# A change to a kernel

A Trainium2 kernel in raw Bass. Each change is traced through the code before it is run; then its result is given, and at the end why.

## The inputs

From the reference program:

~~~python
D_MODEL = 1024
BATCH = 1
SEQ = 1024
DEPTH = 1
CTX_LEN = 256
GRID_W = 64
MIX_WIDTH = D_MODEL
HY_WIDTH = MIX_WIDTH // 2
HG_WIDTH = MIX_WIDTH - HY_WIDTH
HG_HEADS = 4
HG_HEAD_DIM = HG_WIDTH // HG_HEADS
HY_ORDER = 2
HY_SHORT = 3
HY_BANDS = 16
HY_POS_DIM = 2 * HY_BANDS + 1
HY_FILTER_HIDDEN = 64
HY_DECAY_TARGET = 1e-2
HY_FAST_DECAY = 0.3
HY_SLOW_DECAY = 1.5
HY_WINDOW_SHIFT = 0.05
CHUNK = 64
N_EXPERTS = 16
CAPACITY_FACTOR = 2
EXPERT_FF = 2 * D_MODEL
IN_COLS = 3 * HY_WIDTH + 5 * HG_WIDTH
EPS = 1e-6
DEPTH_2 = 2
MIX_W = D_MODEL
FOURIER_W = MIX_W // 4
FOURIER_GROUPS = 4
FOURIER_GD = FOURIER_W // FOURIER_GROUPS
POOL_W = MIX_W // 4
POOL_WINDOWS = (2, 4, 8, 16)
POOL_GD = POOL_W // len(POOL_WINDOWS)
ATTN_W = MIX_W - FOURIER_W - POOL_W
QK_DIM = 64
V_DIM = 2 * QK_DIM
N_HEADS = ATTN_W // V_DIM
QK_W = N_HEADS * 2 * QK_DIM
Q_BLOCK = 128
ROPE_THETA = 10000.0
A_OFF = 0
B_OFF = A_OFF + FOURIER_W
Q_OFF = B_OFF + POOL_W
K_OFF = Q_OFF + QK_W
def setup_inputs(seed=0):
    out = dict(first_inputs(seed))
    for name, value in second_inputs(seed + 1).items():
        if name != "x":
            out[name + "_2"] = value
    return out
def setup_inputs(seed=0):
    import zlib
    import numpy as np
    out = dict(_drawn_inputs(seed))
    spreads = {}
    factors = {'ctx': 8.0,
     'c_ctx': 8.0,
     'hy_conv_b': 5.138,
     'hy_pos_b1': 3.801,
     'hy_freq1': 8.0,
     'hy_pos_b2': 3.218,
     'hy_freq2': 8.0,
     'hy_norm_g': 5.101,
     'hg_lb': 5.534,
     'hg_norm_g': 7.145,
     'norm2_g': 4.88,
     'ctx_2': 2.706,
     'norm_g_2': 4.217,
     'qk_norm_g_2': 8.0,
     'lam_vecs_2': 8.0,
     'subln_g_2': 7.177}
    for name, (base, spread) in spreads.items():
        noise = np.random.default_rng([zlib.crc32(name.encode()), seed]).standard_normal(out[name].shape)
        drawn = base * np.exp(spread * noise) if base else spread * noise
        out[name] = jnp.asarray(drawn.astype(out[name].dtype))
    for name, factor in factors.items():
        out[name] = (out[name] * factor).astype(out[name].dtype)
    return out
~~~

## The kernel

This version passes the check below. Parts that the changes do not touch are left out, as marked.

~~~python
import math
from contextlib import ExitStack, contextmanager
import concourse.bass as bass
import numpy as np
from concourse import mybir
F32 = mybir.dt.float32
F32R = mybir.dt.float32r
BF16 = mybir.dt.bfloat16
U32 = mybir.dt.uint32
ALU = mybir.AluOpType
ACT = mybir.ActivationFunctionType
AX = mybir.AxisListType.X
P = 128
D = 1024
KD = D // P
# ... lines 16 to 20 left out
BANK = 512
GRID = 64
# ... lines 23 to 25 left out
LEVELS = 7
HFF = 64
# ... lines 28 to 44 left out
        self.sem, self.n = sem, 0
# ... lines 46 to 51 left out
        self.sem, self.base = sem, 0
    def at(self, k):
        return self.base + 16 * k
    def close(self, k):
        self.base += 16 * k
class Core:
    def __init__(self, nc, io, tap):
        self.nc, self.io, self.tap = nc, io, tap
# ... lines 60 to 64 left out
        self.load = [Lane(self.sem(f"load_done_{i}")) for i in range(12)]
        self.store = [Lane(self.sem(f"store_done_{i}")) for i in range(8)]
        self.hstore = [Lane(self.sem(f"store_done_hw_{i}")) for i in range(8)]
    def sem(self, name):
        return self.stack.enter_context(self.nc.semaphore(name))
    def stored(self, eng, lanes):
        for lane in lanes:
            eng.wait_ge(lane.sem, lane.at(0))
    def dram(self, name, shape, dt=F32):
        kind = "ExternalOutput" if self.tap and name in self.tap else "Internal"
        return self.nc.dram_tensor(name, shape, dt, kind=kind).ap()
    def keep(self, name, shape, dt=F32):
        return self.stack.enter_context(self.nc.sbuf_tensor(name, shape, dt))
class Stage:
    def __init__(self, core, name):
        self.core, self.nc, self.name = core, core.nc, name
# ... lines 81 to 85 left out
    def sb(self, name, shape, dt=F32):
        return self.stack.enter_context(self.nc.sbuf_tensor(f"{self.name}_{name}", shape, dt))
# ... lines 88 to 90 left out
    def sem(self, name):
        core = self.core
        s = core.zeroed_sems.pop() if core.zeroed_sems else core.sem(f"stage_{core.n_stage_sems}_{self.name}_{name}")
        core.n_stage_sems += 1
        core.used_sems.append(s)
        return s
# ... lines 97 to 100 left out
        core = self.core
        mine, core.used_sems = core.used_sems, []
# ... lines 103 to 111 left out
VEC_A = [("c", 8), ("c_ctx", 8), ("c_2", 8), ("c_ctx_2", 8), ("norm1_g", 8), ("norm2_g", 8),
         ("norm_g_2", 16), ("hy_norm_g", 4), ("hg_norm_g", 1), ("hy_conv_w", 36), ("hy_conv_b", 12)]
VEC_B = [("hg_lb", 16), ("pool_scale_2", 4), ("subln_g_2", 2), ("ada_b", 48)]
VEC_C = [("hy_pos_b1", 1), ("hy_freq1", 1), ("hy_pos_b2", 1), ("hy_freq2", 1)]
class Parts:
    def __init__(self, st, name, shape):
        self.high, self.low = st.sb(name + "_high", shape, F32R), st.sb(name + "_low", shape, F32R)
# ... lines 119 to 121 left out
    nc.tensor.matmul(out, lhs[0], rhs[0], start=start, stop=False)
    nc.tensor.matmul(out, lhs[0], rhs[1], start=False, stop=False)
    return nc.tensor.matmul(out, lhs[1], rhs[0], start=False, stop=stop)
def offsets(vec):
    at, n = {}, 0
    for name, k in vec:
# ... lines 128 to 139 stand in the diff
        self.ss, self.rms = core.hy_rms[:, 0:2], core.hy_rms[:, 2:4]
        self.rooted = st.sem("first_rooted")
    def root_of(self, act, t):
        lane, count = self.lanes[t]
        act.wait_ge(lane.sem, lane.at(count))
        self.core.act(act, self.nc.scalar.activation(self.junk, self.x[t], ACT.Square, accum_out=self.ss[:, t:t + 1]))
        self.nc.scalar.activation(self.rms[:, t:t + 1], self.ss[:, t:t + 1], ACT.Sqrt, bias=self.core.eps[:, 0:1],
                                  scale=1.0 / D).then_inc(self.rooted, 1)
    def scale_by_root(self, dve, t):
        dve.wait_ge(self.rooted, t + 1)
        self.core.dve(dve, self.nc.vector.reciprocal(self.rms[:, t:t + 1], self.rms[:, t:t + 1]))
        self.core.dve(dve, self.nc.vector.tensor_scalar(self.x[t], self.x[t], self.rms[:, t:t + 1], None, ALU.mult))
def stage_mods(core, ahead_w, ahead_x, x):
    nc, io = core.nc, core.io
    groups = [("ada_w", 0, g) for g in range(4)]
# ... lines 155 to 162 stand in the diff
        w = [Parts(st, f"w{i}", [P, KD, BANK]) for i in range(RP)]
        lbmax, lbd = st.sb("lbmax", [P, 8]), st.sb("lbd", [P, 2, 8])
        lbe, lbs = st.sb("lbe", [P, 2, 8]), st.sb("lbs", [P, 8])
# ... lines 166 to 210 stand in the diff
                        last = nc.tensor.transpose(bank[1][:, o:o + 2], rows[i][:, s * P:(s + 1) * P],
                                                   core.ident[0:2, 0:2])
                    last.then_inc(turned, 1)
                for i in range(len(groups)):
                    for k in range(KD):
                        if k % (KD // 2) == 0:
                            pe.wait_ge(low, 1 + 2 * i + k // (KD // 2) + 1)
                        last = product(nc, bank[2 + i][0:2, :], silu[:, k:k + 9:8],
                                       w[i % RP][:, k, :], k == 0, k == KD - 1)
                    last.then_inc(w_used, 1)
                    if i:
                        to_columns(i - 1)
# ... lines 223 to 238 stand in the diff
                for t in range(2):
                    front.root_of(act, t)
# ... lines 241 to 254 stand in the diff
                core.dve(dve, nc.vector.tensor_tensor(core.lb[:, 0, :], lbe[:, 0, :], lbs[:, :], ALU.mult))
                core.dve(dve, nc.vector.tensor_tensor(core.lb[:, 1, :], lbe[:, 1, :], lbs[:, :], ALU.mult))
                dve.wait_ge(silu_done, 1)
                nc.vector.tensor_tensor(silu.low[:, :], silu_all[:, :], silu.high[:, :].bitcast(F32),
                                        ALU.subtract).then_inc(low, 1)
                def add_bias(i):
                    c = slice(i * BANK, (i + 1) * BANK)
                    dve.wait_ge(w_used, i + 1)
                    nc.vector.tensor_tensor(rows[i][:, :], bank[2 + i][0:2, :], bias[:, c], ALU.add
                                            ).then_inc(bias_added, 1)
                dve.wait_ge(biases, 16)
                for i in range(len(groups)):
                    for s, c in enumerate(halves):
# ... lines 268 to 274 left out
                add_bias(len(groups) - 1)
                dve.wait_ge(turned, len(groups))
                step(nc.vector.tensor_copy(core.mod1[:, 0:16, :], bank[1][:, 0:32].rearrange("p (c v) -> p c v", v=2)))
                for out, m, c0, v, g in (
                        (core.sc[0], core.mod1, 8, 0, AT_A["norm1_g"]), (core.sc[1], core.mod1, 8, 1, AT_A["norm1_g"])):
# ... lines 280 to 286 stand in the diff
    l, g = LATE[i]
    return core.io["w_mod_2"][l, k0 * P:k1 * P, g * BANK:(g + 1) * BANK].rearrange("(k p) n -> p k n", p=P)
def late_rows(core, i):
    l, g = LATE[i]
    return core.mod_rows[1 + l][:, g * BANK:(g + 1) * BANK]
def late_product(core, out, raw, k):
    return core.nc.tensor.matmul(out, core.silu[:, 16 + k:16 + k + 9:8], raw, start=(k == 0), stop=(k == KD - 1))
class Vectors:
    FIRST, STEPS, SLOTS, DONE = 10, 4, 4, 6
    COLS, ROWS = (6, 7, 8, 9), (4, 5, 10, 11)
    def __init__(self, core, st, whole, x, junk):
        self.core, self.nc = core, core.nc
        self.jobs = [("col", g) for g in self.COLS] + [("row", g) for g in self.ROWS] + [("late", i) for i in range(LATE_EARLY)]
        self.N, self.NC, self.NR = len(self.jobs), len(self.COLS), len(self.ROWS)
        self.raw = [st.sb(f"vec{i}", [P, KD // 2, BANK]) for i in range(self.SLOTS)]
# ... lines 302 to 304 left out
        self.bias = [x[1 + r // 2][0:2, r % 2 * BANK:(r % 2 + 1) * BANK] for r in range(4)]
        self.bias_of = [(x[1 + i][0:2, 0:D], self.ROWS[2 * i]) for i in range(2)]
        self.loaded = [st.dma_sem(f"vec_loaded{i}") for i in range(self.SLOTS)]
        (self.half_used, self.summed, self.finished, self.biased, self.copied, self.picks, self.biases) = (
            st.sem(k) for k in ("vec_half_used", "vec_summed", "vec_finished", "vec_biased", "vec_copied", "vec_picks", "vec_biases"))
# ... lines 310 to 316 left out
        j, half = divmod(h, 2)
# ... lines 318 to 322 left out
        src = (late_weights(self.core, g, k, k + KD // 2) if kind == "late" else
               self.core.io["ada_w"][0, k * P:(k + KD // 2) * P, g * BANK:(g + 1) * BANK].rearrange("(k p) n -> p k n", p=P))
        pool.dma_start(self.raw[h % self.SLOTS][:, :, :], src).then_inc(self.loaded[h % self.SLOTS], 16)
    def load_biases(self, sp):
        for to, g in self.bias_of:
            sp.dma_start(to, self.core.io["ada_b"][0][g * BANK:(g + 2) * BANK].partition_broadcast(2)).then_inc(self.biases, 16)
    def add(self, dve, q):
        j, c = divmod(q, self.STEPS)
        kind, _ = self.jobs[j]
# ... lines 332 to 353 left out
        kind, _ = self.jobs[j]
# ... lines 355 to 374 left out
    def columns(self, dve):
        core, c0 = self.core, 4 * self.COLS[0]
# ... lines 377 to 386 left out
    def add_bias(self, dve, j):
        r = j - self.NC
        dve.wait_ge(self.finished, j + 1)
        if r == 0:
            dve.wait_ge(self.biases, 32)
        self.reuse_row(dve, r)
        self.nc.vector.tensor_tensor(self.rows[r % 2], self.row_bank[r % 2][0:2, :], self.bias[r], ALU.add).then_inc(self.biased, 1)
# ... lines 394 to 411 left out
    def close(self):
        for r in range(2):
            self.kept[r].close((self.N - self.NC) // 2)
# ... lines 415 to 417 left out
        self.core, self.nc = core, core.nc
        self.N = len(LATE) - LATE_MID
        self.raw = [t.rearrange("p (k n) -> p k n", n=BANK) for t in x]
        self.acc = [[t[:, v * BANK:(v + 1) * BANK] for v in range(2)] for t in whole]
        self.rows = [t[0:2, 0:BANK] for t in spent]
        self.bank = banks
        self.high, self.low = ([t[:, 4 * v:4 * v + 4, :].rearrange("p h t -> p (h t)") for v in range(2)] for t in staged)
# ... lines 425 to 476 left out
        to = self.bank[j % 2][0:2, :]
# ... lines 478 to 496 left out
class Waves:
    LOAD, LAYER, BEND, WRAP, SINE, KEEP = 10, (12, 17), (13, 18), (14, 19), (15, 20), 22
    def __init__(self, core, st, x):
        self.core, self.nc = core, core.nc
# ... lines 501 to 505 left out
        io = self.core.io
# ... lines 507 to 535 left out
    def keep(self, sp):
        sp.wait_ge(self.sines, 2)
        sp.dma_start(self.core.hy_wave, self.wave).then_inc(self.kept, 16)
class LateMods:
    RING, ROWS, N = 2, 2, LATE_MID
    def __init__(self, core, st, rows):
        self.core, self.nc = core, core.nc
        self.raw = [st.sb(f"raw{i}", [P, KD, BANK]) for i in range(self.RING)]
        self.rows = rows
        self.bank = st.banks(2)
        self.done, self.copied = (core.sem(f"late_{k}") for k in ("product", "rows_copied"))
        self.lane, self.kept = core.load[9:9 + self.RING], core.hstore[0:self.ROWS]
    def load(self, sp, j):
        if j >= self.RING:
            sp.wait_ge(self.done, j - self.RING + 1)
        sp.dma_start(self.raw[j % self.RING][:, :, :], late_weights(self.core, LATE_EARLY + j, 0, KD)
                     ).then_inc(self.lane[j % self.RING].sem, 16)
    def products(self, pe, j, k0=0, k1=KD):
        if k0 == 0:
            if j >= 2:
                pe.wait_ge(self.copied, j - 1)
            pe.wait_ge(self.lane[j % self.RING].sem, self.lane[j % self.RING].at(j // self.RING + 1))
# ... lines 558 to 573 left out
    def close(self):
        for r in range(self.RING):
            self.lane[r].close(len(range(r, self.N - LATE_EARLY, self.RING)))
        for r in range(self.ROWS):
            self.kept[r].close(len(range(r, self.N - LATE_EARLY, self.ROWS)))
def stage_front(core, name, segs, order, groups, rope=None, space=None, late=None, given=None, follow=False, mod=None,
                ahead=None, filter_inputs=None, vectors=False):
    nc, io = core.nc, core.io
    tiles = [None] * (NT + NC_)
    for src, sc, sh, t0 in segs:
# ... lines 584 to 588 left out
    N, G = len(jobs), len(groups)
    first, final = {}, {}
    for i, (g, _) in enumerate(jobs):
# ... lines 592 to 607 left out
    with Stage(core, name) as st:
# ... lines 609 to 630 left out
        bank = st.banks(8)
        (rms_done, xn_done, turned, out_a, out_v, split, done, copied_a, copied_v, high, low, w_free) = (
            st.sem(k) for k in ("rms", "xn", "turned", "out_a", "out_v", "split", "product", "copied_a", "copied_v",
                                "high", "low", "w_free"))
# ... lines 635 to 655 left out
        if late is not None:
            cols = core.mod2[late]
# ... lines 658 to 670 left out
        def x_loaded(eng, t):
            lane, count = x_lane(t)
            eng.wait_ge(lane.sem, lane.at(count))
# ... lines 674 to 685 left out
        with st.block() as block:
            @block.sync
            def _(sp):
# ... lines 689 to 698 left out
                if space:
                    sp.dma_start(gain1, io["final_g"].partition_broadcast(P)).then_inc(gain1_loaded, 16)
                for t in range(2, 4):
                    load_x(t)
                if R:
# ... lines 704 to 706 left out
                    sp.dma_start(gain[:, :, :], rope.partition_broadcast(P)).then_inc(inputs, 16)
# ... lines 708 to 767 left out
            def _(pool):
# ... lines 769 to 806 left out
                def keep(t):
                    pool.wait_ge(rescaled, t - FIRST + 1)
                    pool.dma_start(core.x2[(t - FIRST) * P:(t - FIRST + 1) * P, :], x2[t % 2]).then_inc(core.store[t % 2].sem, 16)
# ... lines 810 to 834 left out
            def _(act):
                def measure_first(t):
# ... lines 837 to 840 left out
                    nc.scalar.activation(rms1[:, t:t + 1], ss1[:, t:t + 1], ACT.Sqrt, bias=core.eps[:, 0:1],
                                         scale=1.0 / D).then_inc(rooted1, 1)
                def measure(t):
# ... lines 844 to 850 left out
                    nc.scalar.activation(rms[:, t:t + 1], ss[:, t:t + 1], ACT.Sqrt, bias=core.eps[:, 0:1],
                                         scale=1.0 / D).then_inc(rms_done, 1)
# ... lines 853 to 949 left out
            def _(pe):
# ... lines 951 to 997 left out
                for i in range(-2, N + 4):
                    if i == -2 and late is not None:
                        pe.wait_ge(mod_whole, 1)
                        nc.tensor.transpose(bank[3][:, 0:48], mod_row, core.ident[0:48, 0:48]).then_inc(mod_turned, 1)
# ... lines 1002 to 1160 left out
HY_RAW, HY_EARLY = 2, 3
# ... lines 1162 to 1165 left out
        self.raw = [rest[:, i * SEQ:(i + 1) * SEQ] for i in range(HY_RAW)]
# ... lines 1167 to 1175 left out
def load_hyena_raw(core, sp, i):
    raw, lane = hyena_raw(core, i)
# ... lines 1178 to 1180 left out
    nc, raw = core.nc, hyena_raw(core, i)[0]
# ... lines 1182 to 1187 left out
    half = SEQ // 2
# ... lines 1189 to 1194 left out
def stage_filter(core, name="filter"):
    nc, io = core.nc, core.io
# ... lines 1197 to 1208 left out
    with Stage(core, name) as st:
# ... lines 1210 to 1221 left out
        half = [st.sb(f"even_odd{i}", [P, HY]) for i in range(2)]
# ... lines 1223 to 1226 left out
        bank = st.banks(8)
# ... lines 1228 to 1232 left out
        core.hyena_start = start = HyenaStart(core)
# ... lines 1234 to 1241 left out
        with st.block() as block:
# ... lines 1243 to 1432 left out
            def _(dve):
# ... lines 1434 to 1503 left out
                for q in range(4, 2 * NQ):
# ... lines 1505 to 1519 left out
                    if c is not None:
                        lane = core.load[c % HY_RAW]
# ... lines 1522 to 1533 left out
class HgrnHead:
    def __init__(self, region):
        flat = lambda a, n: region[:, a:a + n]
# ... lines 1537 to 1545 left out
    for to, s in ((r0, d), (c, 1 - d)):
# ... lines 1547 to 1551 left out
    for to, s in ((r0, d), (c, 1 - d)):
# ... lines 1553 to 1556 left out
    return nc.scalar.activation(z, z, ACT.Identity, bias=lb0, scale=lb1)
# ... lines 1558 to 1563 left out
def stage_hyena(core, name="hyena"):
    nc, io = core.nc, core.io
    CH, TH = HY // P, SEQ // 2
    HB, FT, UN = BANK // 2, TH // P, 2 * TH // P
    RAW, RSP = 3, 2
    HELPED = range(CH + 2, 3 * CH)
    with Stage(core, name) as st:
# ... lines 1571 to 1575 left out
        at = [0]
# ... lines 1577 to 1591 left out
        bank = st.banks(8)
# ... lines 1593 to 1620 left out
        with st.block() as block:
            @block.sync
            def _(sp):
# ... lines 1624 to 1626 left out
                for i in range(HY_EARLY + 1, 3 * CH):
                    if i in tables:
                        src, dst, loaded = tables[i]
# ... lines 1630 to 1641 left out
            def _(pool):
                for o in range(2):
# ... lines 1644 to 1654 left out
                    for f in range(FT):
                        F, Q = o * FT + f, o * (FT - 1) + f
# ... lines 1657 to 1679 left out
            def _(act):
# ... lines 1681 to 1708 left out
                def side_term(i, r):
                    w0, b0 = AT_A["hy_conv_w"], AT_A["hy_conv_b"]
                    if r == 0:
                        lane, count = raw_lane(i)
# ... lines 1713 to 1903 left out
            def _(dve):
                step = lambda ins: core.dve(dve, ins)
                def conv(i):
                    lane, count = raw_lane(i)
# ... lines 1908 to 1926 left out
                def sum_products(o, f):
                    n, F = UN * o + 2 * f, o * FT + f
                    a, b, e = slots(o, f)
                    lane, t = core.load[4 + F % RSP], term[F % 2]
# ... lines 1931 to 2045 left out
def stage_hgrn(core, name="hgrn"):
    nc, io = core.nc, core.io
    H, TL, UT = HG_HEADS, NT + NC_, NT // 2
# ... lines 2049 to 2051 left out
    NSB = -(-2 * STEPS // SB)
    PAIRS, RING = NT // 2, 4
# ... lines 2054 to 2058 left out
        core.out_raw = out_st.sb("raw", [P, 4, BANK])[:, :, :]
        core.out_y = tuple(out_st.sb(k, [P, 4, P], F32R)[:, :, :] for k in ("y_high", "y_low"))
        core.out_split = split_high[:, :, :], out_st.sb("split_low", [P, 4, BANK], F32R)[:, :, :]
    with Stage(core, name) as st:
# ... lines 2063 to 2072 left out
        C = [head.c] + [st.sb(f"c{i}", [P, 2 * TOK])[:, :] for i in (1, 2)]
        tree = st.sb("tree", [P, 3 * TOK])[:, :]
        st.sb("gap1", [P, 32])
        core.out_w = st.sb("out_w", [P, 4, BANK])
# ... lines 2077 to 2079 left out
        core.out_first = out_o, out_g
        core.out_hyena = head.out_hyena.rearrange("p (k t) -> p k t", t=P)
        core.out_early, core.out_piece = st.dma_sem("out_early"), st.dma_sem("out_piece")
        bank = st.banks(8)
# ... lines 2084 to 2098 left out
        def final(h, d, array, t):
            flat = now(h, LEVELS) if t % 2 == (d + array) % 2 else C[h % 3]
# ... lines 2101 to 2117 left out
        with st.block() as block:
# ... lines 2119 to 2169 left out
            def _(act):
# ... lines 2171 to 2210 left out
                def block_copy(h, half, j):
# ... lines 2212 to 2214 left out
                    width = 1 << j
# ... lines 2216 to 2295 left out
            def _(pe):
# ... lines 2297 to 2346 left out
                def state(h, k):
# ... lines 2348 to 2352 left out
                    if before >= 0 and not (h == H - 1 and k == 1):
                        h0, k0 = divmod(before, NSB)
# ... lines 2355 to 2505 left out
def stage_mix_norm(core, raw, yo, hT, logits, name="mixout"):
    nc, io = core.nc, core.io
    H = HG_HEADS
    WP = 4
    RY, RX = 3, 4
    with Stage(core, name) as st:
# ... lines 2512 to 2522 left out
        w1_high, _, w1_low = piece("w1_high"), piece("split_high"), piece("w1_low")
# ... lines 2524 to 2530 left out
        bank = st.banks(7)
        routing, routed, hyena_rest = st.sem("routing"), st.sem("routed"), st.sem("hyena_rest")
        hyena, gain, rooted, silu, gated, turned, placed, done, added, w_high, w_low, y_high, y_low = (
# ... lines 2534 to 2791 left out
        which, part = divmod(r, 2)
        w = core.io["exp_w3" if which else "exp_w1"][0][e]
        src = w[part * BANK:(part + 1) * BANK, side * D:(side + 1) * D]
    else:
        q = i - 2 * FG
        src = core.io["exp_w2"][0][e][q * BANK:(q + 1) * BANK, :]
    sp.dma_start(raw[n % len(raw)][:, :].rearrange("p (k n) -> p k n", n=D), src.rearrange("(k p) n -> p k n", p=P)
                 ).then_inc(core.load[n % len(raw)].sem, 16)
def stage_router(core, scores, raw, late, first, name="router"):
    nc, io = core.nc, core.io
# ... lines 2802 to 2815 left out
        bank = st.banks(4)
# ... lines 2817 to 2993 left out
def stage_moe(core, raw, yo, first, late, follow, following_x, name="moe"):
    nc, io = core.nc, core.io
    RW, RP = len(raw), 3
    with Stage(core, name) as st:
# ... lines 2998 to 3000 left out
        bank = st.banks(8)
# ... lines 3002 to 3004 left out
        high, low, xplaced = first.high, first.low, first.xplaced
# ... lines 3006 to 3010 left out
        core.last_scatter = last_scatter
        (gain, w_used, silu, hidden, hturn, hhigh, hplaced, yout) = (
            st.sem(k) for k in ("gain", "w_used", "silu", "hidden",
                                "h_turned", "h_high", "h_placed", "y_out"))
# ... lines 3015 to 3017 left out
        with st.block() as block:
            @block.sync
            def _(sp):
                sp.dma_start(g2, core.mod_rows[0][0, 5 * D:6 * D].partition_broadcast(P)).then_inc(gain, 16)
# ... lines 3022 to 3059 left out
            def _(pe):
# ... lines 3061 to 3070 left out
                def up_piece(e, i):
# ... lines 3072 to 3074 left out
                    if part == 0 and n:
                        if which:
                            pe.wait_ge(hidden, 2 * n)
                        else:
                            pe.wait_ge(silu, 2 * n)
# ... lines 3080 to 3086 left out
                    last.then_inc(w_used, 1)
# ... lines 3088 to 3097 left out
                def down(e, q):
# ... lines 3099 to 3110 left out
                    last.then_inc(w_used, 1)
# ... lines 3112 to 3130 left out
            def _(act):
                def split_high(u):
# ... lines 3133 to 3135 left out
                    if u >= RP:
                        act.wait_ge(w_used, u - RP + 1)
# ... lines 3138 to 3156 left out
                for e in range(E):
                    for i in range(UNITS):
# ... lines 3159 to 3162 left out
                        if i == 1 or i == 5:
                            act.wait_ge(w_used, e * UNITS + i + 1)
                            for f in range(i // 4 * 2, i // 4 * 2 + 2):
# ... lines 3166 to 3170 left out
                                nc.scalar.activation(sa[n % 2][:, :], bank[n % 2][:, :], ACT.Silu).then_inc(silu, 1)
# ... lines 3172 to 3176 left out
            def _(dve):
# ... lines 3178 to 3190 left out
                def result(e):
                    dve.wait_ge(w_used, (e + 1) * UNITS)
# ... lines 3193 to 3201 left out
                for e in range(E):
                    for i in range(UNITS):
# ... lines 3204 to 3206 left out
                        if i == 3 or i == 7:
                            dve.wait_ge(w_used, e * UNITS + i + 1)
                            for f in range(i // 4 * 2, i // 4 * 2 + 2):
                                n = e * FG + f
                                dve.wait_ge(silu, n + 1)
# ... lines 3212 to 3225 left out
def load_first_head(core, sp):
    for m in range(2):
        for dst, src in zip(core.head_parts, (core.q_parts, core.k_high, core.k_low)):
            sp.dma_start(dst[:, m, :].bitcast(F32), src[m, :, :]).then_inc(core.load[2 + m].sem, 16)
    sp.dma_start(core.head_v[:, :, :], core.v_tok[:, 0:P].rearrange("(t p) c -> p t c", p=P)).then_inc(core.load[0].sem, 16)
def stage_attend(core, l, tiles_q, y_att, ahead, name):
    nc, io = core.nc, core.io
    TL = NT + NC_
    items = [(h, t, 0 if t < NT else NT, TL) for h in range(HEADS2) for t in tiles_q]
    N = len(items)
    LAG, PAIR = 3, 2
    groups = [(h, h * len(tiles_q) + t) for h in range(HEADS2) for t in range(0, len(tiles_q), PAIR)]
# ... lines 3238 to 3249 left out
    with Stage(core, name) as st:
# ... lines 3251 to 3260 left out
        scored, bounded, exped, inverted, scaled, mixed, turned, placed, odone, ocopied, vectors, lsum, lexp, lam = (
# ... lines 3262 to 3264 left out
        with st.block() as block:
            @block.sync
            def _(sp):
                def load_head(h):
                    if h >= 2:
                        sp.wait_ge(scored, 2 * (h - 1) * nq)
                    for m in range(2):
                        lane = core.load[2 + 2 * (h % 2) + m]
                        for dst, src in ((q_parts, core.q_parts), (k_high, core.k_high), (k_low, core.k_low)):
                            sp.dma_start(dst[h % 2][:, m, :].bitcast(F32), src[2 * h + m, :, :]).then_inc(lane.sem, 16)
                core.stored(sp, core.hstore[0:8])
                sp.dma_start(lv[:, :, :], io["lam_vecs_2"][l].partition_broadcast(P)).then_inc(vectors, 16)
                for h in range(HEADS2):
# ... lines 3278 to 3284 left out
                    if h == 1:
                        for dst, src, lane in ahead:
                            sp.dma_start(dst, src).then_inc(core.load[lane].sem, 16)
            @block.tensor
            def _(pe):
                def score(i, m):
                    h, t, k0, k1 = items[i]
                    hb, tok = h % 2, slice(t * P, (t + 1) * P)
                    if i % nq == 0:
                        lane = core.load[2 + 2 * hb + m]
                        pe.wait_ge(lane.sem, lane.at(3 * (h // 2 + 1)))
# ... lines 3296 to 3316 left out
                def values(i, s):
# ... lines 3318 to 3322 left out
                    k0, n = items[i0][2], blocks(i0)
# ... lines 3324 to 3344 left out
            def _(act):
                def exps(i, m):
# ... lines 3347 to 3350 left out
                    nc.scalar.activation(p[i % (LAG + 1)][m][:, 0:n], scores[m][:, 0:n], ACT.Exp,
                                         bias=nb[:, i, m:m + 1], accum_out=sums[:, i, m:m + 1]).then_inc(exped, 1)
# ... lines 3353 to 3383 left out
            def _(dve):
# ... lines 3385 to 3395 left out
                def lam_products():
                    dve.wait_ge(vectors, 16)
# ... lines 3398 to 3428 left out
def load_out_weights(core, sp, l, raw, p, to=None):
    half, part = divmod(p, 2)
# ... lines 3431 to 3433 left out
def stage_mix2(core, l, segs, a, tab, first_u, y_att, y_mix, raw, name):
    nc, io = core.nc, core.io
    TL = sum(n for _, n in segs)
    W = TL * P
    RQ = 4
    with Stage(core, name) as st:
        eo = [st.sb(f"eo{i}", [P, 2, QUARTER]) for i in range(2)]
        tabc = [st.sb(f"tabc{i}", [P, NC_, CTX]) for i in range(2)]
        F = [[st.sb(f"f{cs}{c}", [P, W]) for c in range(2)] for cs in range(2)]
# ... lines 3443 to 3455 left out
        bank = st.banks(8)
        loaded_u = [st.dma_sem(f"loaded_u{i}") for i in range(len(u))]
        edges_loaded, padded, combined = st.sem("edges_loaded"), st.sem("padded"), st.sem("combined")
        (ones_set, small, zeroed, ctx_tables, mdone, mcopied, fdone, fcopied, pool_done, normed,
         silu, rooted, inverted, squared, summed, spread, product_done, placed) = (st.sem(k) for k in (
# ... lines 3461 to 3465 left out
        cols = [(c, min(BANK, W - c)) for c in range(0, W, BANK)]
# ... lines 3467 to 3474 left out
        with st.block() as block:
            @block.sync
            def _(sp):
# ... lines 3478 to 3497 left out
                for pos in range(2, KD):
                    k = gates[pos]
                    if pos >= 3:
                        was = pos - 3
                        sp.wait_ge(normed if was < 4 else placed, (was % 4 + 1) * len(cols))
# ... lines 3503 to 3594 left out
            def _(act):
                def open_gate(pos):
                    g = gate[pos % 3][:, :]
                    act.wait_ge(core.load[pos % 3].sem, core.load[pos % 3].at(pos // 3 + 1))
                    nc.scalar.activation(g, g, ACT.Silu).then_inc(silu, 1)
# ... lines 3600 to 3634 left out
            def _(dve):
# ... lines 3636 to 3641 left out
                def norm(m):
                    hd, (c0, n) = m // len(cols), cols[m % len(cols)]
                    dve.wait_ge(spread, m + 1)
                    dve.wait_ge(silu, hd + 1)
# ... lines 3646 to 3687 left out
                for i, (kind, c, c0, n) in enumerate(pjobs):
                    k = 2 * kind + c
                    dve.wait_ge(product_done, i + 1)
                    dve.wait_ge(silu, 4 + k + 1)
# ... lines 3692 to 3704 left out
def stage_out2(core, l, halves, raw, space, rows, following, following_x, name):
    nc, io = core.nc, core.io
    n_tiles = len(rows)
    WP = 4
    RY = 3
    with Stage(core, name) as st:
# ... lines 3711 to 3722 left out
        bank = st.banks(8)
        gates, done, scaled, added, w_high, w_low, y_high, y_low = (st.sem(k) for k in (
            "gates", "product", "scaled", "added", "w_high", "w_low", "y_high", "y_low"))
        with st.block() as block:
            @block.sync
            def _(sp):
# ... lines 3729 to 3734 left out
                sp.dma_start(gate_bias[:, :], io["b_mod_2"][l, 2 * D:3 * D].partition_broadcast(P)).then_inc(gates, 16)
# ... lines 3736 to 3747 left out
            pieces = [(p, s) for p in range(WP) for s in range(2 if p else 4)]
# ... lines 3749 to 3815 left out
            def _(pool):
                def low(t):
                    for j in range(2):
                        pool.wait_ge(y_high, 2 * t + j + 1)
                        c = slice(4 * j, 4 * j + 4)
                        nc.gpsimd.tensor_tensor(y[t % RY].low[:, c, :], halves[j][:, :, t * P:(t + 1) * P],
                                                y[t % RY].high[:, c, :].bitcast(F32), ALU.subtract).then_inc(y_low, 1)
                low(0)
                for t, (_, dst, _) in enumerate(rows):
# ... lines 3825 to 3827 left out
                    pool.dma_start(dst, out[t % 3][:, :]).then_inc(core.store[t % 3].sem, 16)
# ... lines 3829 to 3831 left out
            core.load[3 + j].close(1 + j)
        for j in range(3):
            core.load[j].close(len(range(j, n_tiles, 3)))
            core.store[j].close(len(range(j, n_tiles, 3)))
def build_program(nc, io, out, tap=None, upto=99):
# ... lines 3837 to 3844 stand in the diff
        core.sc = [core.keep(f"sc{i}", [P, 8]) for i in range(7)]
        core.eps, core.silu = core.keep("eps", [P, 1]), core.keep("silu", [P, 32])
        core.head0 = core.keep("head0", [P, 2, HG_HEADS])
        core.hy_gain = core.keep("hy_gain", [P, 2, HY // P])
        core.hy_rms, core.hy_rstd = core.keep("hy_rms", [P, NT]), core.keep("hy_rstd", [P, NT])
        core.moe_idx, core.moe_gate = core.keep("moe_idx", [P, E], U32), core.keep("moe_gate", [P, E])
        core.mod_rows = [core.dram("mod_rows1", [2, 48 * P]), core.dram("mod_rows2", [2, 24 * P]),
                         core.dram("mod_rows3", [2, 24 * P])]
# ... lines 3853 to 3855 left out
def run_first(core, out):
    io = core.io
    core.hy_wave = core.dram("hy_wave", [HFF, SEQ])
    with Stage(core, "first") as st:
        raw, x = st.sb("raw", [P, KD, BANK]), [st.sb(f"x{i}", [P, D]) for i in range(4)]
# ... lines 3861 to 3867 left out
def run_first_projection(core, given):
    io = core.io
    win, (wave, w0, w1, skips) = given
    core.filter_in = win, wave, [w[:, :].rearrange("p (s c) -> p s c", s=2) for w in (w0, w1)], [
        skips[:, o * HY:(o + 1) * HY] for o in range(2)]
    def filter_inputs(sp):
# ... lines 3874 to 3879 left out
        for o in range(2):
            sp.dma_start(core.filter_in[3][o], io["hy_bias"][0][o].partition_broadcast(P)).then_inc(core.load[10].sem, 16)
        sp.dma_start(win[:, :, :], io["t_window"].rearrange("(j p) c -> p j c", p=P)).then_inc(core.load[11].sem, 16)
    core.proj_t = core.dram("proj_t", [24 * P, TOK])
    core.vg = core.dram("vg", [TOK, 2 * BANK])
    m = core.mod1
    groups = []
    for src, dst, tiles in ((4, 0, NT + NC_), (7, 1, NT)):
# ... lines 3888 to 3890 left out
    for src, dst, ctx in ((0, 0, False), (1, 1, False), (2, 2, False), (3, 3, False), (5, 4, True), (6, 5, True)):
# ... lines 3892 to 3901 left out
    core.spectra = core.dram("spectra", [2, 2, SEQ, HY])
    stage_filter(core)
def run_hyena(core, out):
    core.mix_t = core.dram("mix_t", [D, SEQ])
    stage_hyena(core)
def run_hgrn(core, out):
    core.hg_o = core.dram("hg_o", [SEQ, HG_HEADS * P])
# ... lines 3909 to 3917 left out
        self.gathered, self.xturn, self.xwhole, self.xplaced, self.high, self.low = (
            core.sem("moe_" + k) for k in ("gathered", "x_turned", "x_whole", "x_placed", "high", "low"))
# ... lines 3920 to 3922 left out
def run_moe(core, out):
# ... lines 3924 to 3931 left out
    with Stage(core, "moe_w") as sw:
# ... lines 3933 to 3942 left out
        def vectors(sp):
# ... lines 3944 to 3972 left out
def load_mod_rows(core, sp, l, to):
    row, bias = to
# ... lines 3975 to 3978 left out
def run_second_front(core, l, space=None, given=None, ahead=None, mod=None):
# ... lines 3980 to 3995 left out
    groups = [(w[:, 3 * BANK:4 * BANK], [("tok", t, 0, BANK, core.v_tok[t * P:(t + 1) * P, :]) for t in order])]
# ... lines 3997 to 4009 left out
def run_second(core, out, l):
# ... lines 4011 to 4019 left out
    TL = NT + nctx
    with Stage(core, name + "_y") as sy:
# ... lines 4022 to 4036 left out
        dst = (core.x3, core.ctx3) if l == 0 else (out[0], None)
# ... lines 4038 to 4055 left out
def tables():
# ... lines 4057 to 4097 left out
    rows, cols = np.arange(SEQ) // GRID, np.arange(SEQ) % GRID
# ... lines 4099 to 4101 left out
    t["t_rope_sin"] = np.concatenate([-np.sin(ar), np.sin(ar), -np.sin(ac), np.sin(ac)], axis=1)
    for n, c_name, s_name, f in ((SEQ, "t_tok_cos", "t_tok_sin", 1.0), (CTX, "t_ctx_cos", "t_ctx_sin", 2.0)):
        turn = np.outer(np.arange(n), np.arange(n)) % n * (2 * math.pi / n)
        t[c_name], t[s_name] = f * np.cos(turn), f * np.sin(turn)
# ... lines 4106 to 4108 left out
    turn = np.outer(np.arange(64), np.arange(64)) % 64 * (2 * math.pi / 64)
    t["t_dim_cos"] = np.kron(np.eye(2), np.cos(turn)) / 256
    t["t_dim_sin"] = np.kron(np.eye(2), np.sin(turn)) / 256
    pos_ = np.concatenate([np.arange(EDGE), SEQ - EDGE + np.arange(EDGE)])
    c = np.stack([w * (1.0 / (np.minimum(pos_ + w // 2 - 1, SEQ - 1) - np.maximum(pos_ - w // 2, 0) + 1)).astype(f32)
                  for w in POOLS])
    t["t_pool_edges"] = np.repeat(c, 64, axis=0).reshape(2, P, 2 * EDGE).transpose(1, 0, 2).reshape(P, 4 * EDGE)
    out = {k: np.ascontiguousarray(v, dtype=np.float32) for k, v in t.items()}
    return out
def kernel(**inputs):
    import concourse.bacc as bacc
# ... lines 4120 to 4126 stand in the diff
    build_program(nc, io, out)
    r = run_bass_kernel_spmd(nc, [{"in_" + k: a for k, a in arrays.items()}], core_ids=[0])
    return r.results[0]["out_x"]
~~~

## The check

Each version is built for the chip and then run in the instruction-level simulator with its race detector on. The run must end, and the outputs must be finite and agree with the reference within bounds. A version can fail by a data race, a semaphore race, a deadlock, NaN or inf, wrong values, a read of memory that it has not written, or a refusal by the build. The simulator fills memory that was never written with NaN and refuses most reads of bytes that still belong to an earlier tile.

## Change 1, to the kernel above

~~~diff
--- before.py
+++ after.py
@@ -128,12 +128,17 @@
         at[name] = n
         n += k
     return at, n
+PACKED = [name for name, _ in VEC_A + VEC_B + VEC_C if name != "ada_b"]
 AT_A, N_A = offsets(VEC_A)
 AT_B, N_B = offsets(VEC_B)
-def as_rows(ap, width):
-    s = " ".join(f"a{i}" for i in range(len(ap.shape)))
-    flat = ap.rearrange(f"{s} -> ({s})")
-    return flat.rearrange("(r w) -> r w", w=width)
+def vector_columns(arrays):
+    cols = np.zeros((P, N_A + N_B + 4), np.float32)
+    at = 0
+    for vec, width in ((VEC_A, P), (VEC_B, P), (VEC_C, HFF)):
+        for name, k in vec:
+            cols[0:width, at:at + k] = arrays[name].reshape(k, width).T
+            at += k
+    return cols
 class FirstTiles:
     def __init__(self, core, st, x, junk, lanes):
         self.core, self.nc, self.x, self.junk, self.lanes = core, core.nc, x, junk, lanes
@@ -155,8 +160,6 @@
     RING = len(groups)
     RP = 2
     with Stage(core, "mods") as st:
-        rows_a, rows_b = st.sb("rows_a", [N_A, P]), st.sb("rows_b", [N_B, P])
-        rows_c = st.sb("rows_c", [4, HFF])
         nc_ = len(groups) * BANK
         silu_all, silu = core.silu, Parts(st, "silu", [P, 32])
         raw = [st.sb(f"raw{i}", [P, KD, BANK]) for i in range(RING)]
@@ -166,45 +169,37 @@
         rows = [st.sb(f"rows{i}", [2, BANK]) for i in range(len(groups))]
         bias = st.sb("bias", [2, nc_])
         bank = st.banks(8)
-        vecs, columns, silu_done, mods_done = (st.sem(x) for x in ("vecs", "columns", "silu", "mods"))
-        cols_copied, w_used, bias_added = (st.sem(x) for x in ("cols_copied", "w_used", "bias_added"))
+        vecs, ident, silu_done, mods_done = (st.sem(x) for x in ("vecs", "ident", "silu", "mods"))
+        lb_less, w_used, bias_added = (st.sem(x) for x in ("lb_less", "w_used", "bias_added"))
         high, low = st.sem("high"), st.sem("low")
         halves = [slice(0, KD // 2), slice(KD // 2, KD)]
         biases, turned, eps_set = st.sem("biases"), st.sem("turned"), st.sem("eps")
         front = FirstTiles(core, st, [t[:, :] for t in x[0:2]], raw[0][:, 0:2, :].rearrange("p k n -> p (k n)"),
-                           [(core.load[i], 2) for i in range(2)])
-        loads = []
-        for dst, vec, width in ((rows_a, VEC_A, P), (rows_b, VEC_B, P), (rows_c, VEC_C, HFF)):
-            r = 0
-            for name, k in vec:
-                loads.append((dst[r:r + k, :], as_rows(io[name], width)))
-                r += k
+                           [(core.load[i], 3) for i in range(2)])
         with st.block() as block:
             @block.sync
             def _(sp):
-                sp.dma_start(core.ident[:, :], io["t_ident"]).then_inc(vecs, 16)
-                for dst, src in loads:
-                    sp.dma_start(dst, src).then_inc(vecs, 16)
-                sp.dma_start(bias[:, :], io["ada_b"][0][0:nc_].partition_broadcast(2)).then_inc(biases, 16)
+                sp.dma_start(core.cols[:, :], io["vectors"]).then_inc(vecs, 16)
                 for i, (name, l, g) in enumerate(groups):
-                    sp.dma_start(raw[i][:, :, :],
-                                 io[name][l, :, g * BANK:(g + 1) * BANK].rearrange("(k p) n -> p k n", p=P)
-                                 ).then_inc(core.load[i].sem, 16)
+                    for s, c in enumerate(halves):
+                        half = slice(s * D // 2, (s + 1) * D // 2)
+                        sp.dma_start(raw[i][:, c, :],
+                                     io[name][l, half, g * BANK:(g + 1) * BANK].rearrange("(k p) n -> p k n", p=P)
+                                     ).then_inc(core.load[i].sem, 16)
+                    if i == 0:
+                        sp.dma_start(core.ident[:, :], io["t_ident"]).then_inc(ident, 16)
+                        sp.dma_start(bias[:, :], io["ada_b"][0][0:nc_].partition_broadcast(2)).then_inc(biases, 16)
+                for i in range(2):
+                    ahead_x(sp, i)
                 ahead_w(sp)
-                for i in range(2):
-                    sp.wait_ge(low, 2 * i + 2)
-                    ahead_x(sp, i)
             @block.gpsimd
             def _(pool):
                 nc.gpsimd.memset(core.eps[:, :], EPS).then_inc(eps_set, 1)
             @block.tensor
             def _(pe):
-                pe.wait_ge(vecs, 16 * (1 + len(loads)))
-                nc.tensor.transpose(bank[0][:, 0:N_A], rows_a[:, :], core.ident[0:N_A, 0:N_A])
-                nc.tensor.transpose(bank[0][:, P:P + N_B], rows_b[:, :], core.ident[0:N_B, 0:N_B])
-                nc.tensor.transpose(bank[0][0:HFF, 2 * P:2 * P + 4], rows_c[:, :],
-                                    core.ident[0:4, 0:4]).then_inc(columns, 1)
                 def to_columns(i):
+                    if i == 0:
+                        pe.wait_ge(ident, 16)
                     pe.wait_ge(bias_added, i + 1)
                     for s in range(4):
                         o = 2 * (4 * i + s)
@@ -223,16 +218,16 @@
                 to_columns(len(groups) - 1)
             @block.scalar
             def _(act):
-                act.wait_ge(cols_copied, 1)
+                act.wait_ge(vecs, 16)
                 core.act(act, nc.scalar.activation(silu_all[:, :], core.col_a[:, 0:32], ACT.Silu))
                 nc.scalar.activation(silu.high[:, :], silu_all[:, :], ACT.Copy).then_inc(silu_done, 1)
-                act.wait_ge(cols_copied, 2)
+                act.wait_ge(lb_less, 1)
                 nc.scalar.activation(lbe[:, :, :], lbd[:, :, :], ACT.Exp).then_inc(mods_done, 1)
                 for i in range(len(groups)):
-                    act.wait_ge(core.load[i].sem, core.load[i].at(1))
                     if i >= RP:
                         act.wait_ge(w_used, i - RP + 1)
-                    for c in halves:
+                    for s, c in enumerate(halves):
+                        act.wait_ge(core.load[i].sem, core.load[i].at(s + 1))
                         nc.scalar.activation(w[i % RP].high[:, c, :], raw[i][:, c, :], ACT.Copy).then_inc(high, 1)
                 act.wait_ge(eps_set, 1)
                 act.wait_ge(low, 2)
@@ -241,14 +236,11 @@
             @block.vector
             def _(dve):
                 step = lambda ins: core.dve(dve, ins)
-                dve.wait_ge(columns, 1)
-                core.dve(dve, nc.vector.tensor_copy(core.col_b[:, :], bank[0][:, P:P + N_B]))
-                core.dve(dve, nc.vector.tensor_copy(core.col_c[:, :], bank[0][0:HFF, 2 * P:2 * P + 4]))
-                nc.vector.tensor_copy(core.col_a[:, :], bank[0][:, 0:N_A]).then_inc(cols_copied, 1)
+                dve.wait_ge(vecs, 16)
                 lb = core.col_b[:, AT_B["hg_lb"]:AT_B["hg_lb"] + 16].rearrange("p (l c) -> p l c", l=2)
                 core.dve(dve, nc.vector.tensor_tensor(lbmax[:, :], lb[:, 0, :], lb[:, 1, :], ALU.max))
                 nc.vector.tensor_tensor(lbd[:, :, :], lb, lbmax[:, :].unsqueeze(1).to_broadcast([P, 2, 8]),
-                                        ALU.subtract).then_inc(cols_copied, 1)
+                                        ALU.subtract).then_inc(lb_less, 1)
                 dve.wait_ge(mods_done, 1)
                 core.dve(dve, nc.vector.tensor_tensor(lbs[:, :], lbe[:, 0, :], lbe[:, 1, :], ALU.add))
                 core.dve(dve, nc.vector.reciprocal(lbs[:, :], lbs[:, :]))
@@ -280,7 +272,7 @@
                     core.dve(dve, nc.vector.scalar_tensor_tensor(out[:, :], m[:, c0:c0 + 8, v], 1.0,
                                                                  core.col_a[:, g:g + 8], ALU.add, ALU.mult))
         for i in range(RING):
-            core.load[i].close(1)
+            core.load[i].close(len(halves))
 LATE = [(l, g) for l in range(2) for g in range(6)]
 LATE_EARLY, LATE_MID = 4, 6
 def late_weights(core, i, k0, k1):
@@ -3837,8 +3829,9 @@
     core = Core(nc, io, tap)
     with core.stack:
         core.ident = core.keep("ident", [P, P])
-        core.col_a, core.col_b = core.keep("col_a", [P, N_A]), core.keep("col_b", [P, N_B])
-        core.col_c = core.keep("col_c", [HFF, 4])
+        core.cols = core.keep("cols", [P, N_A + N_B + 4])
+        core.col_a, core.col_b = core.cols[:, 0:N_A], core.cols[:, N_A:N_A + N_B]
+        core.col_c = core.cols[0:HFF, N_A + N_B:N_A + N_B + 4]
         core.lb = core.keep("lb", [P, 2, 8])
         core.mod1 = core.keep("mod1", [P, 48, 2])
         core.mod2 = [core.keep(f"mod2_{l}", [P, 24, 2]) for l in range(2)]
@@ -4120,7 +4113,9 @@
     from concourse.bass_utils import run_bass_kernel_spmd
     nc = bacc.Bacc("TRN2", target_bir_lowering=False, num_devices=1)
     arrays = {k: np.ascontiguousarray(v) for k, v in inputs.items()}
+    arrays["vectors"] = vector_columns(arrays)
     arrays.update(tables())
+    arrays = {k: v for k, v in arrays.items() if k not in PACKED}
     io = {k: nc.dram_tensor("in_" + k, a.shape, mybir.dt.from_np(a.dtype), kind="ExternalInput").ap()
           for k, a in arrays.items()}
     out = nc.dram_tensor("out_x", (1, SEQ, D), F32, kind="ExternalOutput").ap()
~~~

### Trace

Step 1. The diff, hunk by hunk.
- Lines 128 ff.: `as_rows` goes; `PACKED` and the host function `vector_columns` appear. It builds a [128, N_A+N_B+4] array.
- Lines 155 ff.: SBUF tiles `rows_a`, `rows_b`, `rows_c` go.
- Lines 166 ff.: semaphores `columns` and `cols_copied` go; `ident` and `lb_less` come. FirstTiles' lane count goes from 2 to 3. SP loads `core.cols` in one DMA and each `raw[i]` in two halves, both on `core.load[i].sem`. `ahead_x` moves before `ahead_w` and loses `sp.wait_ge(low, 2 * i + 2)`. The three transposes into `bank[0]` go, and `to_columns(0)` waits on `ident`.
- Lines 223 ff.: ACT waits `vecs` and `lb_less`, and waits `core.load[i].at(s + 1)` per half.
- Lines 241 ff.: DVE loses three copies out of `bank[0]`.
- Lines 280 ff.: `close(1)` becomes `close(len(halves))`.
- Lines 3837 ff.: `col_a`, `col_b`, `col_c` become views of `core.cols`.
- Lines 4120 ff.: `vectors` joins `arrays`; the names in `PACKED` leave.

Step 2. Host packing. N_A = 6*8 + 16 + 4 + 1 + 36 + 12 = 117, and N_B = 16 + 4 + 2 + 48 = 70, so `cols` has 191 columns. The old path took row r of the flat array, `width` wide, and transposed it to column r. `arrays[name].reshape(k, width).T` gives the same column. For `hy_conv_w`, 36*128 = 4608 = 3 * 1536, which fits three taps over 1536 channels. VEC_C fills rows 0 to 63; the rest are zeros, so the DMA writes every byte of the tile. `ada_b` is packed and also kept for the bias load. Whether a hidden line still reads an io name from `PACKED` is not printed.

Step 3. The views. `core.cols[:, 0:N_A]` is 117 columns, `col_b` spans 117 to 186, and `col_c` spans 187 to 190 on partitions 0 to 63. Their writer is `sp.dma_start(core.cols[:, :], io["vectors"]).then_inc(vecs, 16)`. ACT's first read follows `act.wait_ge(vecs, 16)`, and DVE's read of `lb` follows its own `dve.wait_ge(vecs, 16)`. One DMA on `vecs`, full count: those reads are ordered.

Step 4. `ident` and `biases`. Each gets a single DMA. PE's first printed use of the identity is in `to_columns(0)`, behind `pe.wait_ge(ident, 16)`; later calls follow it on the PE. The bias rows are read behind `dve.wait_ge(biases, 16)`. Both close.

Step 5. The removed PE and DVE handshake. `columns` and `cols_copied` vanish with all of their waits and increments. `lb_less` is raised once, by the subtract into `lbd`, and ACT waits for 1 before `Exp`. `mods_done` returns to DVE. The chain is SP to DVE to ACT to DVE, with no cycle. `bank[0]` loses its printed writers and readers in this stage together.

Step 6. Does the count of the weight lanes add up? Take base B. For i = 0, SP issues `raw[0][:, 0:4, :]` with +16 and then `raw[0][:, 4:8, :]` with +16, both on `core.load[0].sem`. Between them stands no wait on SP. ACT waits B+16 for s = 0 and B+32 for s = 1. Group 1 uses load[1] and so on to group 3 with load[3]. The totals are right: after both halves the semaphore has risen by 32, and `close(2)` moves the base by 32.

Step 7. What does B+16 mean while both halves are in flight? The Trainium skill, on DMA, says that a copy is split over up to 16 engines that each add 1 as they finish, and that two DMAs in flight sharing one semaphore let a wait for the first one's count pass on the second one's early completions. A [128, ...] half goes to 16 engines. Suppose engine 0 has finished both halves and engine 15 neither: 15 increments from half 0 plus 1 from half 1 make 16. ACT then copies `raw[0][:, 0:4, :]` while engine 15's partitions are still pending. Being on the same SP queue does not repair this: the page orders descriptors per engine, not completions across engines. So `act.wait_ge(core.load[i].sem, core.load[i].at(s + 1))` with s = 0 can be met by different increments. The same holds for i = 1, 2, 3.

Step 8. Does the s = 1 wait fare better? For i = 2 and 3 the two halves are all that the printed lines put on the lane, so B+32 needs every increment. For i = 0 and 1 the front's lane is `(core.load[i], 3)`, which means a third DMA of 16, from `ahead_x(sp, i)`, lands on the same semaphore. The body of `ahead_x` is not printed, but the count 3 against two halves shows it. Before the change, SP held it behind `sp.wait_ge(low, 2 * i + 2)`; `low` reaches that value only after DVE subtracted a half of group i, thus after ACT passed its wait on that lane. That wait is gone. Now B+32 can be met by 31 increments of the halves and one of x, or by other mixtures. It is a second instance of the same fault.

Step 9. Could some other wait order the two DMAs? SP's printed queue holds `cols`, the halves, `ident`, `bias`, `ahead_x` and `ahead_w`, with no `wait_ge` among the lines printed in that block. The waits on ACT before the first lane wait, `vecs` and `lb_less` among them, say nothing about half 1. The fault stands for every i.

Step 10. The front's own read. `root_of(act, t)` waits `lane.at(3)` = B+48, the sum of all three DMAs on that lane, so that read of x is ordered. Its junk output overlays `raw[0][:, 0:2, :]`, written after `act.wait_ge(low, 2)`, as before: `low` is raised once for silu and then for group 0's first half, whose DVE body is left out.

Step 11. Space: three row tiles leave the stage, while `cols` takes 191 columns in place of 117 + 70 + 4. Nothing grows.

Step 12. Weighing. Values, shapes, views and the removed handshake hold. The per-half waits on a shared lane do not: the first is met at group 0, half 0, and the dropped `low` wait adds another for lanes 0 and 1. Data read early from `raw` would be the consequence, but the ambiguous wait is the root and is what a semaphore check meets first. The forecast is a semaphore race, with some chance that the checker treats same-queue DMAs as ordered and lets it through.

Verdict before the run: it fails with a semaphore race (chance of passing: 14 in 100).

### Result

The version failed with a semaphore race.

~~~text
SemaphoreRace: Activation (I-208) waits for semaphore $103 load_done_0 >= 16, which can be met by SP (I-53) (incremented it to 16) and also by SP (I-63) (incremented it to 48): on hardware the wait may pass after either.
~~~

## Trying a fix

Steps 7 and 8 found it: I-53 is `raw[0]`'s first half; I-63, the tenth later SP DMA, is likely `ahead_x(sp, 0)` on `load_done_0`. A repair needs one semaphore per half, all four groups, leaving the lanes to x. That keeps half waits and the early x loads.

~~~diff
--- before.py
+++ after.py
@@ -175,6 +175,7 @@
         halves = [slice(0, KD // 2), slice(KD // 2, KD)]
         biases, turned, eps_set = st.sem("biases"), st.sem("turned"), st.sem("eps")
+        arrived = [[st.sem(f"arrived{i}_{s}") for s in range(len(halves))] for i in range(RING)]
         front = FirstTiles(core, st, [t[:, :] for t in x[0:2]], raw[0][:, 0:2, :].rearrange("p k n -> p (k n)"),
-                           [(core.load[i], 3) for i in range(2)])
+                           [(core.load[i], 1) for i in range(2)])
         with st.block() as block:
             @block.sync
@@ -186,5 +187,5 @@
                         sp.dma_start(raw[i][:, c, :],
                                      io[name][l, half, g * BANK:(g + 1) * BANK].rearrange("(k p) n -> p k n", p=P)
-                                     ).then_inc(core.load[i].sem, 16)
+                                     ).then_inc(arrived[i][s], 16)
                     if i == 0:
                         sp.dma_start(core.ident[:, :], io["t_ident"]).then_inc(ident, 16)
@@ -228,5 +229,5 @@
                         act.wait_ge(w_used, i - RP + 1)
                     for s, c in enumerate(halves):
-                        act.wait_ge(core.load[i].sem, core.load[i].at(s + 1))
+                        act.wait_ge(arrived[i][s], 16)
                         nc.scalar.activation(w[i % RP].high[:, c, :], raw[i][:, c, :], ACT.Copy).then_inc(high, 1)
                 act.wait_ge(eps_set, 1)
@@ -272,6 +273,4 @@
                     core.dve(dve, nc.vector.scalar_tensor_tensor(out[:, :], m[:, c0:c0 + 8, v], 1.0,
                                                                  core.col_a[:, g:g + 8], ALU.add, ALU.mult))
-        for i in range(RING):
-            core.load[i].close(len(halves))
 LATE = [(l, g) for l in range(2) for g in range(6)]
 LATE_EARLY, LATE_MID = 4, 6
~~~

Each half's semaphore has one DMA of 16 and one wait for 16, so nothing else can meet it. Lanes 0 and 1 carry only x here: `root_of` waits for `at(1)`, and with no close the next stage's count is still relative to the same x load. The risks are eight more stage semaphores, though they should join the reused pool, and left-out lines that assume another lane count or read a packed input. A pass is likely. Chance of passing: 83 in 100.

The patched version passed the check.

The pass bears out the cause, and the patch cures it: all eight halves have their own semaphore, so neither the half waits nor the early x loads are given up. The eight were changed together, so the run does not prove that groups 2 and 3 needed it. That lanes 0 and 1 carry only x, and that the pool absorbs eight semaphores, were guesses at left-out lines. The patched version was not run on a chip.

## Why change 1 failed

The rule is the one that step 7 takes from the Trainium skill's DMA page: a count shows that the data of the DMAs it stands for landed only if no increment of another DMA can fill it. An increment that the wait does not count is safe when it is ordered after the wait, or after the increments that the wait counts. In the passing kernel each weight group was one DMA on its lane, and `sp.wait_ge(low, 2 * i + 2)` held the x load until ACT's wait had passed. A chip could be harmed too: the page reports stale reads on trn2, in one test program, from this pattern.

The trace in hindsight. The forecast was right. Step 7 decided it, with step 8: several unordered DMAs on one lane. Step 7 paired the s = 0 wait with half 1 alone; the message names an increment to 48, the third on the lane, which step 8 brought in for the s = 1 wait. Half 1 against half 0 falls under the same rule, but no message shows it; nor does one show step 8's second instance or groups 2 and 3. In the patched version each half has a semaphore to itself. The result settles step 12's doubt whether same-queue DMAs count as ordered: the two that the message names, both issued by SP, do not. Step 8's reading of the unprinted `ahead_x` rested on the count 3 and agrees with the 48.

To carry over. When a load is split into several DMAs on one semaphore, or a wait that held back a later DMA on it is removed, check that each count waited for can be met only by the DMAs it stands for. Where it cannot, order the later DMA after the wait or after the DMAs that the wait counts, wait for the sum of all the DMAs in flight on the semaphore, or give each its own semaphore.
